# Reordered attention tail: last pairs' value products, inverse transpose, output-projection sides and first stream tile across TensorE, ScalarE and VectorE

A Trainium2 kernel in raw Bass, reviewed for correctness before it was run.

## The reference

~~~python
import jax, jax.numpy as jnp
from jax import lax
import numpy as np
D_MODEL = 1024
BATCH = 1
SEQ = 512
DEPTH = 2
HEAD_DIM = 64
N_GROUPS = 4
GROUP_WIDTH = D_MODEL // N_GROUPS
D_MIX = N_GROUPS * GROUP_WIDTH
A_Q_HEADS = GROUP_WIDTH // HEAD_DIM
A_KV_HEADS = 2
D_Q_HEADS = GROUP_WIDTH // HEAD_DIM
D_KV_HEADS = 2
B_HEADS = GROUP_WIDTH // HEAD_DIM
C_HEADS = GROUP_WIDTH // HEAD_DIM
CONV_WIDTH = 3
WINDOW = 128
BLOCK = 128
GRID_W = 64
AXIS_DIM = HEAD_DIM // 2
ROPE_THETA = 10000.0
D_FF = 4 * D_MODEL
LN_EPS = 1e-5
RMS_EPS = 1e-6
DN_ALPHA = (2 * DEPTH) ** 0.25
DN_BETA = (8 * DEPTH) ** -0.25
NEG_INF = -1e30
SPLIT_SIZES = (
    A_Q_HEADS * HEAD_DIM, A_KV_HEADS * HEAD_DIM, A_KV_HEADS * HEAD_DIM,
    GROUP_WIDTH, GROUP_WIDTH, GROUP_WIDTH,
    GROUP_WIDTH,
    D_Q_HEADS * HEAD_DIM, D_KV_HEADS * HEAD_DIM, D_KV_HEADS * HEAD_DIM,
)
D_IN_PROJ = 2048
kernel_name = 'hymba_style_hybrid_encoder'
def layer_norm(x, g, b):
    xf = x.astype(jnp.float32)
    mu = jnp.mean(xf, axis=-1, keepdims=True)
    var = jnp.mean(jnp.square(xf - mu), axis=-1, keepdims=True)
    return ((xf - mu) * lax.rsqrt(var + LN_EPS) * g + b).astype(x.dtype)
def rms_norm(x, g):
    xf = x.astype(jnp.float32)
    return (xf * lax.rsqrt(jnp.mean(jnp.square(xf), axis=-1, keepdims=True) + RMS_EPS) * g).astype(x.dtype)
def split_columns(h):
    parts, start = [], 0
    for size in SPLIT_SIZES:
        parts.append(h[..., start:start + size])
        start += size
    return parts
def split_heads(t, n_heads):
    return t.reshape(t.shape[0], t.shape[1], n_heads, HEAD_DIM)
def windowed_gqa_sink(q, k, v, sink):
    b_, s_, hq, hd = q.shape
    hkv = k.shape[2]
    g_ = hq // hkv
    nblk = s_ // BLOCK
    qb = q.reshape(b_, nblk, BLOCK, hkv, g_, hd)
    def windows(t):
        tp = jnp.pad(t, ((0, 0), (BLOCK, BLOCK), (0, 0), (0, 0))).reshape(b_, nblk + 2, BLOCK, hkv, hd)
        return jnp.concatenate([tp[:, :-2], tp[:, 1:-1], tp[:, 2:]], axis=2)
    kw, vw = windows(k), windows(v)
    scores = jnp.einsum('bnqkgd,bnskd->bnkgqs', qb, kw, preferred_element_type=jnp.float32) * (hd ** -0.5)
    q_pos = jnp.arange(s_).reshape(nblk, BLOCK)
    k_pos = (jnp.arange(nblk)[:, None] - 1) * BLOCK + jnp.arange(3 * BLOCK)[None, :]
    dist = jnp.abs(q_pos[:, :, None] - k_pos[:, None, :])
    valid = (dist <= WINDOW) & ((k_pos >= 0) & (k_pos < s_))[:, None, :]
    slopes = jnp.exp2(-8.0 * jnp.arange(1, hq + 1, dtype=jnp.float32) / hq).reshape(hkv, g_)
    bias = -slopes[None, :, :, None, None] * dist.astype(jnp.float32)[:, None, None, :, :]
    scores = jnp.where(valid[:, None, None], scores + bias, NEG_INF)
    sink_col = jnp.broadcast_to(sink.astype(jnp.float32).reshape(hkv, g_, 1, 1), scores.shape[:-1] + (1,))
    probs = jax.nn.softmax(jnp.concatenate([scores, sink_col], axis=-1), axis=-1)[..., :-1]
    out = jnp.einsum('bnkgqs,bnskd->bnqkgd', probs.astype(v.dtype), vw)
    return out.reshape(b_, s_, hq * hd)
def short_conv_mixer(u, gate_b, gate_c, conv_w):
    z = gate_c * u
    y = lax.conv_general_dilated(
        z, conv_w[:, None, :], window_strides=(1,),
        padding=((CONV_WIDTH // 2, CONV_WIDTH // 2),),
        dimension_numbers=('NWC', 'WIO', 'NWC'),
        feature_group_count=z.shape[-1])
    return gate_b * y
def fourier_mixer(u):
    b_, s_, c_ = u.shape
    ug = u.astype(jnp.float32).reshape(b_, s_, C_HEADS, c_ // C_HEADS)
    y = jnp.fft.fft2(ug, axes=(1, 3), norm='ortho').real
    return y.reshape(b_, s_, c_).astype(u.dtype)
def rotate_half_axis(seg, ang):
    m = ang.shape[-1]
    c = jnp.cos(ang)[None, :, None, :]
    s = jnp.sin(ang)[None, :, None, :]
    x1, x2 = seg[..., :m], seg[..., m:]
    return jnp.concatenate([x1 * c - x2 * s, x2 * c + x1 * s], axis=-1)
def axial_rope(t, ang_row, ang_col):
    tf = t.astype(jnp.float32)
    out = jnp.concatenate([rotate_half_axis(tf[..., :AXIS_DIM], ang_row),
                           rotate_half_axis(tf[..., AXIS_DIM:], ang_col)], axis=-1)
    return out.astype(t.dtype)
def dense_gqa_blocks(q, k, v):
    b_, s_, hq, hd = q.shape
    hkv = k.shape[2]
    g_ = hq // hkv
    nblk = s_ // BLOCK
    qb = q.reshape(b_, nblk, BLOCK, hkv, g_, hd).transpose(1, 0, 2, 3, 4, 5)
    def one_block(q_blk):
        sc = jnp.einsum('bqkgd,bskd->bkgqs', q_blk, k, preferred_element_type=jnp.float32) * (hd ** -0.5)
        p = jax.nn.softmax(sc, axis=-1)
        return jnp.einsum('bkgqs,bskd->bqkgd', p.astype(v.dtype), v)
    out = lax.map(one_block, qb)
    return out.transpose(1, 0, 2, 3, 4, 5).reshape(b_, s_, hq * hd)
def setup_inputs(seed: int = 0) -> dict:
    key = jax.random.key(seed)
    ks = jax.random.split(key, 16)
    f32 = jnp.float32
    nrm = lambda k, shape: jax.random.normal(k, shape, dtype=f32)
    return {
        'x': nrm(ks[0], (BATCH, SEQ, D_MODEL)),
        'ln_in_g': 1.0 + 0.02 * nrm(ks[1], (D_MODEL,)),
        'ln_in_b': 0.02 * nrm(ks[2], (D_MODEL,)),
        'w_in': nrm(ks[3], (DEPTH, D_MODEL, D_IN_PROJ)) * D_MODEL ** -0.5,
        'conv_w': nrm(ks[4], (DEPTH, CONV_WIDTH, GROUP_WIDTH)) * CONV_WIDTH ** -0.5,
        'sink': 0.5 * nrm(ks[5], (DEPTH, A_Q_HEADS)),
        'qn_g': 1.0 + 0.02 * nrm(ks[6], (DEPTH, HEAD_DIM)),
        'kn_g': 1.0 + 0.02 * nrm(ks[7], (DEPTH, HEAD_DIM)),
        'grp_g': 1.0 + 0.02 * nrm(ks[8], (DEPTH, D_MIX)),
        'w_out': nrm(ks[9], (DEPTH, D_MIX, D_MODEL)) * (D_MIX ** -0.5) * DN_BETA,
        'ln1_g': 1.0 + 0.02 * nrm(ks[10], (DEPTH, D_MODEL)),
        'ln1_b': 0.02 * nrm(ks[11], (DEPTH, D_MODEL)),
        'w1': nrm(ks[12], (DEPTH, D_MODEL, D_FF)) * (D_MODEL ** -0.5) * DN_BETA,
        'w2': nrm(ks[13], (DEPTH, D_FF, D_MODEL)) * (D_FF ** -0.5) * DN_BETA,
        'ln2_g': 1.0 + 0.02 * nrm(ks[14], (DEPTH, D_MODEL)),
        'ln2_b': 0.02 * nrm(ks[15], (DEPTH, D_MODEL)),
    }
def reference(x, ln_in_g, ln_in_b, w_in, conv_w, sink, qn_g, kn_g, grp_g, w_out,
              ln1_g, ln1_b, w1, w2, ln2_g, ln2_b):
    f32 = jnp.float32
    b_, s_, _ = x.shape
    rows = s_ // GRID_W
    row_idx = jnp.repeat(jnp.arange(rows), GRID_W)
    col_idx = jnp.tile(jnp.arange(GRID_W), rows)
    inv_freq = ROPE_THETA ** (-jnp.arange(0, AXIS_DIM, 2, dtype=f32) / AXIS_DIM)
    ang_row = row_idx.astype(f32)[:, None] * inv_freq[None, :]
    ang_col = col_idx.astype(f32)[:, None] * inv_freq[None, :]
    h = layer_norm(x, ln_in_g, ln_in_b)
    for l in range(DEPTH):
        proj = h @ w_in[l]
        a_q, a_k, a_v, b_u, b_b, b_c, c_u, d_q, d_k, d_v = split_columns(proj)
        out_a = windowed_gqa_sink(split_heads(a_q, A_Q_HEADS), split_heads(a_k, A_KV_HEADS),
                                  split_heads(a_v, A_KV_HEADS), sink[l])
        out_b = short_conv_mixer(b_u, b_b, b_c, conv_w[l])
        out_c = fourier_mixer(c_u)
        qd = axial_rope(rms_norm(split_heads(d_q, D_Q_HEADS), qn_g[l]), ang_row, ang_col)
        kd = axial_rope(rms_norm(split_heads(d_k, D_KV_HEADS), kn_g[l]), ang_row, ang_col)
        out_d = dense_gqa_blocks(qd, kd, split_heads(d_v, D_KV_HEADS))
        g = grp_g[l]
        mix = jnp.concatenate(
            [rms_norm(o, g[i * GROUP_WIDTH:(i + 1) * GROUP_WIDTH])
             for i, o in enumerate((out_a, out_b, out_c, out_d))], axis=-1)
        h = layer_norm(DN_ALPHA * h + mix @ w_out[l], ln1_g[l], ln1_b[l])
        ffn = jnp.square(jax.nn.relu(h @ w1[l])) @ w2[l]
        h = layer_norm(DN_ALPHA * h + ffn, ln2_g[l], ln2_b[l])
    return h
_drawn_inputs = setup_inputs
def setup_inputs(seed=0):
    import zlib
    import numpy as np
    out = dict(_drawn_inputs(seed))
    spreads = {}
    factors = {'sink': 8.0, 'qn_g': 8.0, 'kn_g': 8.0, 'grp_g': 5.751}
    for name, (base, spread) in spreads.items():
        noise = np.random.default_rng([zlib.crc32(name.encode()), seed]).standard_normal(out[name].shape)
        drawn = base * np.exp(spread * noise) if base else spread * noise
        out[name] = __import__('jax').numpy.asarray(drawn.astype(out[name].dtype))
    for name, factor in factors.items():
        out[name] = (out[name] * factor).astype(out[name].dtype)
    return out
~~~

## The kernel before

This version passed the check below.

Parts that the change does not touch are left out, as marked.

~~~python
import math
from contextlib import ExitStack
import numpy as np
import concourse.bass as bass
from concourse import mybir
F32 = mybir.dt.float32
F32R = mybir.dt.float32r
ALU = mybir.AluOpType
ACT = mybir.ActivationFunctionType
AX_X = mybir.AxisListType.X
P = 128
D_MODEL = 1024
SEQ = 512
DEPTH = 2
HEAD_DIM = 64
GROUP = 256
D_FF = 4 * D_MODEL
WINDOW = 128
GRID_W = 64
AXIS_DIM = HEAD_DIM // 2
ROPE_THETA = 10000.0
LN_EPS = 1e-5
RMS_EPS = 1e-6
ALPHA = (2 * DEPTH) ** 0.25
A_HEADS = 4
TOK = SEQ // P
KT = D_MODEL // P
BANK = 512
BLOCK = 2048
RAW = 2
RING = 4
PARTS = 4
PART = BLOCK // PARTS
IN_BLOCKS = 2 * D_MODEL // (BLOCK // KT)
OUT_BLOCKS = 4
CHUNKS = D_FF // D_MODEL
CHUNK_BLOCKS = 8
MLP0 = IN_BLOCKS + OUT_BLOCKS
BLOCKS = MLP0 + CHUNKS * CHUNK_BLOCKS
MLP_G0 = 48
HALF_TOK = SEQ // 2
HALF_KT = KT // 2
CHUNK_G = 22
CHUNK_OPERANDS = 11
W0, W1, W2, W3, B11, T1, T2, B22, T3, B21, T4 = range(CHUNK_OPERANDS)
SLOT = (0, 1, 2, 3, 0, 1, 2, 3, 1, 0, 2)
RELEASED = {W2: 0, W3: 0, B11: 2, T1: 4, T2: 6, B22: 8, T3: 12, B21: 10, T4: 14}
NEXT_RELEASED = (18, 20)
A11, A12, A22, S1, S2, S3, S4 = range(7)
CHUNK_ADDS = 14
LANDED = (MLP0 // RAW + 2 * CHUNKS, MLP0 // RAW + 3 * CHUNKS)
QK = GROUP + P
QK_HEADS = QK // HEAD_DIM
UNITS = 32
HALF = SEQ // 2 + 1
COL_CONV, COL_GRP, COL_HEADS, COL_SINK = 0, 6, 10, 14
N_COLS = 18
PER_LAYER = dict(
# ... lines 59 to 80 left out
STAGES = 4
PAIRS = UNITS // 2
EARLY = 3
# ... lines 84 to 95 left out
SIDE_STEPS = {-1: [("s", 0)]}
# ... lines 97 to 101 left out
SIDE = sum((SIDE_STEPS[_step] for _step in sorted(SIDE_STEPS)), [])
FIRST_OF = {}
# ... lines 104 to 113 left out
def build(nc, x_in, w_in, cols_in, rows_in, qk_gain_in, rope_in, dist_in, dft_in, head_dft_in, ident_first_in, out):
    ctx = ExitStack()
    with ctx:
        sems = {}
        def sem(name):
            sems[name] = ctx.enter_context(nc.semaphore(name))
# ... lines 120 to 210 left out
        bank = [ctx.enter_context(nc.psum_tensor(f"bank{i}", [P, BANK], F32)) for i in range(8)]
# ... lines 212 to 330 left out
        def _(pe):
            pe.wait_ge(ident_landed, 16)
            pe.wait_ge(const_set, 2)
            def three(dst, s_hi, s_lo, m_hi, m_lo, first, last):
                pe.matmul(dst, s_hi, m_hi, start=first, stop=False)
                pe.matmul(dst, s_hi, m_lo, start=False, stop=False)
                return pe.matmul(dst, s_lo, m_hi, start=False, stop=last)
            def turn_half(l, which, t, half):
                wait(pe, l, "normed", 2 * TOK * which + 2 * t + half + 1)
                for c in range(4):
# ... lines 341 to 343 left out
            def turn(l, t):
                if t >= 1:
                    wait(pe, l, "h_lo", 2 * (t - 1) + 2)
                turn_half(l, 0, t, 0)
                turn_half(l, 0, t, 1)
            def w_cols(b, kt, width, c0, n):
                o = kt * width + c0
# ... lines 351 to 375 left out
            for l in range(DEPTH):
# ... lines 377 to 500 left out
                for kv in range(2):
                    turn_keys(bank[6 + kv], dk_twice, kv)
                def side(k):
                    item = SIDE[k]
                    b = bank[6 + k % 2]
# ... lines 506 to 531 left out
                            last = three(b[:], mix_hi[:, c, t * P:(t + 1) * P], mix_lo[:, c, t * P:(t + 1) * P],
                                         *w_cols(IN_BLOCKS + g, j, D_MODEL, n * BANK, BANK), j == 0, j == 1)
                        last.then_inc(sems["products"], 1)
                def turn_stream(t):
                    name, n = {1: ("prob_copied", UNITS), 2: ("mix_lo", 10), 3: ("added", 32)}[t]
                    wait(pe, l, name, n)
                    turn_half(l, 1, t, 0)
                    turn_half(l, 1, t, 1)
                for ct in range(2):
                    wait(pe, l, "freq_copied", ct + 1)
                    done = 0
                    for which, n, at in ((0, HALF // 2 + 1, 0), (1, HALF // 2 - 1, HALF + 1), (0, HALF // 2, 1), (1, HALF // 2, HALF)):
                        last = pe.matmul(bank[4 + ct][:, at:at + 2 * n - 1:2], head_dft[:, which, :],
                                         freq[:, ct, done:done + n], start=True, stop=True)
                        done += n
                    last.then_inc(sems["mixed"], 1)
                side(0)
                def turn_inverse(q):
                    wait(pe, l, "inv_widened", q + 1)
                    for j in range(2):
                        last = pe.transpose(bank[4 + q % 2][:, GROUP + j * P:GROUP + (j + 1) * P], inv_wide[:, j * P:(j + 1) * P], ident)
                    last.then_inc(sems["inv_turned"], 1)
                def sum_quad(q):
                    wait(pe, l, "out_square_added", q + 1)
                    pe.matmul(bank[4 + q % 2][:, GROUP:GROUP + 1], head_square[:, 0:P], ones[:], start=True, stop=True)\
                      .then_inc(sems["quad_sum"], 1)
                def turn_probs(u):
                    _, _, _, _, k0, k1 = unit(u)
                    wait(pe, l, "probs", u + 1)
                    if u >= 2:
                        wait(pe, l, "prob_copied", u - 1)
                    for i in range(k1 - k0):
                        last = pe.transpose(bank[2 + u % 2][:, i * P:(i + 1) * P], stage[:, u % STAGES, i * P:(i + 1) * P], ident)
                    last.then_inc(sems["prob_turned"], 1)
                def take_values(p):
                    in_d, j, _, _, k0, k1 = unit(2 * p)
                    wait(pe, l, "prob_copied", 2 * p + 2)
                    if p == 0:
                        wait(pe, l, "fourier_out", 2)
                    if p % 2 == 0 and p >= 4:
                        wait(pe, l, "square_mean", 2 + p // 2 - 1)
                    for i in range(k1 - k0):
                        for kv in range(2):
                            d = slice(kv * HEAD_DIM, (kv + 1) * HEAD_DIM)
                            v = dv[:, k0 + i, d] if in_d else tk[:, k0 + i, 2 * P + kv * HEAD_DIM:2 * P + (kv + 1) * HEAD_DIM]
                            done = pe.matmul(bank[4 + (p // 2) % 2][d, j * P:(j + 1) * P], v, pT[p % 2][:, kv, i * P:(i + 1) * P],
                                             start=(i == 0), stop=(i == k1 - k0 - 1))
                            if i == k1 - k0 - 1:
                                done.then_inc(sems["attended"], 1)
                for p in range(PAIRS):
                    for u in pair(p):
                        if u >= 2:
                            scores(u)
                    for k in sides_of(p):
                        side(k)
                    if p >= 3 and p % 2:
                        take_values(p - 3)
                        take_values(p - 2)
                    if quad_scaled_in(p) is not None:
                        turn_inverse(quad_scaled_in(p))
                    for u in pair(p - 1):
                        turn_probs(u)
                    if quad_high_in(p) is not None:
                        sum_quad(quad_high_in(p))
                wait(pe, l, "probs", UNITS)
                turn_half(l, 1, 0, 0)
                take_values(PAIRS - 2)
                for u in pair(PAIRS - 1):
                    turn_probs(u)
                sum_quad(6)
                turn_half(l, 1, 0, 1)
                take_values(PAIRS - 1)
                turn_inverse(7)
                last_sides = list(sides_of(PAIRS))
                side(last_sides[0])
                side(last_sides[1])
                sum_quad(7)
                turn_stream(1)
                side(last_sides[2])
                side(last_sides[3])
                def hidden(m, kt, t0, t1, first, last):
                    s_hi, s_lo = w_cols(m // 2, kt, 2 * P, (m % 2) * P, P)
                    c = slice(t0 * P, t1 * P)
                    return three(bank[m][:, c], s_hi, s_lo, h_hi[:, kt, c], h_lo[:, kt, c], first, last)
                def operand_ready(c, i):
                    pe.wait_ge(sems["w_lo"], operand(l, c, i + 1))
                def hidden_tile(c, m):
                    if m % 2 == 0:
                        operand_ready(c, m // 2)
                    for kt in range(KT):
                        last = hidden(m, kt, 0, TOK, kt == 0, kt == KT - 1)
                    last.then_inc(sems["products"], 1)
                def half_product(a, b, dst, t, kt, first):
                    q = slice(t * P, (t + 1) * P)
                    s_hi, s_lo = hid_hi[:, kt, a, q], hid_lo[:, kt, a, q]
                    m_hi, m_lo = w_cols(SLOT[b], kt, BANK, 0, BANK)
                    start, stop, goes_on = first and kt == 0, kt == HALF_KT - 1, not first
                    pe.matmul(bank[dst + t][:], s_hi, m_hi, start=start, stop=False, skip_group_check=goes_on)
                    pe.matmul(bank[dst + t][:], s_hi, m_lo, start=False, stop=False, skip_group_check=goes_on)
                    done = pe.matmul(bank[dst + t][:], s_lo, m_hi, start=False, stop=stop, skip_group_check=goes_on)
                    if kt == HALF_KT - 1:
                        done.then_inc(sems["products"], 1)
                def halves(c, last_chunk):
                    def added(n):
                        pe.wait_ge(sems["added"], l * PER_LAYER["added"] + c * CHUNK_ADDS + (32 + n))
                    def hidden_ready(n):
                        pe.wait_ge(sems["hidden_lo"], l * 12 * CHUNKS + c * 12 + n)
                    operand_ready(c, B11)
                    for t in range(2):
                        pe.wait_ge(sems["relu"], l * 32 + c * KT + (6 + t + 1))
                        for kt in range(HALF_KT):
                            if t == 0:
                                hidden_ready(3 * kt + 1)
                            half_product(A11, B11, 6, t, kt, True)
                    operand_ready(c, T1)
                    for kt in range(HALF_KT):
                        hidden_ready(3 * kt + 3)
                        for t in range(2):
                            half_product(S1, T1, 4, t, kt, True)
                    for a, b, dst, first, n in ((S2, T2, 6, False, 1), (S4, B22, 4, False, 3), (A12, B21, 2, True, None),
                                                (S3, T3, 6, False, 5), (A22, T4, 6, False, 11)):
                        operand_ready(c, b)
                        for t in range(2):
                            if n is not None:
                                added(n + t)
                            for kt in range(HALF_KT):
                                if last_chunk and l < DEPTH - 1 and b == T4 and (t, kt) == (0, 3):
                                    turn(l + 1, 0)
                                half_product(a, b, dst, t, kt, first)
                def hidden_early(m):
                    if m % 2 == 0:
                        operand_ready(0, m // 2)
                    for kt in range(KT):
                        if m == EARLY - 1 and kt == 2:
                            turn_stream(3)
                        hidden(m, kt, 0, 2, kt == 0, kt == KT - 1)
                wait(pe, l, "h_lo", 8 + 4)
                hidden_early(0)
                hidden_early(1)
                turn_stream(2)
                hidden_early(2)
                wait(pe, l, "h_lo", 8 + 8)
                for m in range(EARLY):
                    for kt in range(KT):
                        last = hidden(m, kt, 2, 4, kt == 0, kt == KT - 1)
                    last.then_inc(sems["products"], 1)
# ... lines 678 to 691 left out
        def _(act):
# ... lines 693 to 702 left out
            def split_gained_half(l, b, j, released):
# ... lines 704 to 706 left out
                act.activation(w_hi[:, b % RING, c], w_raw[:, b % RAW, c], ACT.Copy, scale=cols[:, g:g + 1])\
                   .then_inc(sems["w_hi" if j else "gained_hi"], 1)
            def stream_high(l, which, t, half):
                wait(act, l, "turned", 8 * which + 2 * t + half + 1)
                src, dst = turned_half(which, t, half)
# ... lines 712 to 734 left out
            split_part(0, 0, 1)
            stream_high(0, 0, 0, 0)
            stream_high(0, 0, 0, 1)
            act.wait_ge(w_landed[0], 16)
            split_part(0, 0, 2)
# ... lines 740 to 749 left out
            with act.Fori(0, DEPTH) as l:
                for t in range(1, TOK):
                    stream_high(l, 0, t, 0)
                    stream_high(l, 0, t, 1)
                split(l, 2)
                split(l, 3)
# ... lines 756 to 826 left out
                    wait(act, l, "mixed", ct + 1)
                    act.copy(sine[:, ct, :], bank[4 + ct][:, HALF:SEQ]).then_inc(sems["sine_copied"], 1)
                def copy_inverse(q):
                    wait(act, l, "inv_turned", q + 1)
                    if q >= 1:
                        wait(act, l, "head_out", q)
                    act.copy(inv_rows[:], bank[4 + q % 2][:, GROUP:]).then_inc(sems["inv_copied"], 1)
                def square_head_out(q):
                    wait(act, l, "head_out", q + 1)
                    if q >= 1:
                        wait(act, l, "quad_sum", q)
                    act.activation(head_square[:], head_out[:, q % 2, :], ACT.Square).then_inc(sems["out_square"], 1)
                def mix_high_quad(q):
                    src, dst = quad_out(q)
                    act.copy(mix_hi[dst], src).then_inc(sems["mix_hi"], 1)
                def split_half(b, half, released):
                    if half == 0:
                        act.wait_ge(w_landed[b % RAW], l * (16 * LANDED[b % RAW]) + 16 * (b // RAW + 1))
                        wait(act, l, "products", released)
                    c = slice(half * BLOCK // 2, (half + 1) * BLOCK // 2)
                    done = act.copy(w_hi[:, b % RING, c], w_raw[:, b % RAW, c])
                    if half == 1:
                        done.then_inc(sems["w_hi"], 1)
                def copy_turned(u):
                    _, _, _, _, k0, k1 = unit(u)
                    wait(act, l, "prob_turned", u + 1)
                    if u >= 4:
                        wait(act, l, "attended", u - 3)
                    act.copy(pT[(u // 2) % 2][:, u % 2, 0:(k1 - k0) * P], bank[2 + u % 2][:, 0:(k1 - k0) * P]).then_inc(sems["prob_copied"], 1)
                def stream_high_tile(t):
                    stream_high(l, 1, t, 0)
                    stream_high(l, 1, t, 1)
                for p in range(PAIRS):
                    if quad_high_in(p) is not None:
                        square_head_out(quad_high_in(p))
                    for u in pair(p):
                        if u >= 2:
                            exponents(u)
                    if p in (0, 1):
                        wait(act, l, "fourier_out", p + 1)
                        wait(act, l, "square_sum", 1)
                        square(p, co[:, p, :])
                        act.copy(mix_hi[:, 2 + p, :], co[:, p, :]).then_inc(sems["mix_hi"], 1)
                    if quad_high_in(p) is not None:
                        mix_high_quad(quad_high_in(p))
                    if quad_scaled_in(p) is not None:
                        copy_inverse(quad_scaled_in(p))
                    for u in pair(p - 1):
                        copy_turned(u)
                    if p in (2, 4):
                        j = p // 2 - 1
                        wait(act, l, "mix_lo", 2)
                        wait(act, l, "dq_copied", j + 1)
                        act.copy(dq_even[:, j, :], dq[:, j, :]).then_inc(sems["dq_hi"], 1)
                        act.copy(dq_odd[:, j, :], dq[:, j, :]).then_inc(sems["dq_hi"], 1)
                    if p in (3, 5):
                        split_gained_half(l, 11, (p - 3) // 2, 16)
                    if p in (6, 7):
                        split_half(12, p - 6, 24)
                    if p in (9, 10):
                        split_half(13, p - 9, 32)
                square_head_out(6)
                mix_high_quad(6)
                for u in pair(PAIRS - 1):
                    copy_turned(u)
                copy_inverse(7)
                stream_high_tile(0)
                def row_moments(i, t, n_added):
                    junk = y[:].rearrange("p a n -> p (a n)")
                    if i:
                        wait(act, l, "row_square", i)
                    wait(act, l, "added", n_added)
                    act.activation(junk, x[:, t, :], ACT.Copy, accum_out=row_sum[:, i:i + 1]).then_inc(sems["row_sum"], 1)
                    wait(act, l, "row_sum", i + 1)
                    act.activation(neg_mean[:, i:i + 1], row_sum[:, i:i + 1], ACT.Copy, scale=-1.0 / D_MODEL).then_inc(sems["neg_mean"], 1)
                    wait(act, l, "neg_mean", i + 1)
                    act.activation(junk, x[:, t, :], ACT.Square, bias=neg_mean[:, i:i + 1], accum_out=row_square[:, i:i + 1])\
                       .then_inc(sems["row_square"], 1)
                wait(act, l, "head_out", 8)
                mix_high_quad(7)
                square_head_out(7)
                stream_high_tile(1)
                row_moments(0, 2, 30)
                row_moments(1, 3, 32)
                stream_high_tile(2)
                stream_high_tile(3)
                def chunk(c, last):
                    def squared(m):
                        act.wait_ge(sems["products"], l * PER_LAYER["products"] + c * CHUNK_G + (MLP_G0 + m + 1))
                        if m >= 2:
                            act.wait_ge(sems["hidden_hi"], l * (12 * CHUNKS) + c * 12 + 3 * (m // 2 - 1) + 2)
                            if m % 2 == 0:
                                act.wait_ge(sems["hidden_sum"], l * (16 * CHUNKS) + c * 16 + 4 * (m // 2))
                            else:
                                act.wait_ge(sems["hidden_lo"], l * (12 * CHUNKS) + c * 12 + 3 * (m // 2 - 1) + 2)
                        act.activation(y[:, m % 2, :], bank[m][:], ACT.Relu, scale=ALPHA ** -0.5).then_inc(sems["relu"], 1)
                        act.wait_ge(sems["relu"], l * 32 + c * KT + (m + 1))
                        act.activation(y[:, m % 2, :], y[:, m % 2, :], ACT.Square).then_inc(sems["hidden_square"], 1)
                        act.wait_ge(sems["hidden_square"], l * 32 + c * KT + (m + 1))
                    def first_quarter(i):
                        act.copy(hid_hi[:, i, A11, :], y[:, 0, 0:HALF_TOK]).then_inc(sems["hidden_hi"], 1)
                    def other_quarters(i):
                        act.copy(hid_hi[:, i, A12:A22 + 1, :], y[:, 1, :].rearrange("p (a n) -> p a n", a=2)).then_inc(sems["hidden_hi"], 1)
                    def sums(i):
                        act.wait_ge(sems["hidden_sum"], l * (16 * CHUNKS) + c * 16 + 4 * (i + 1))
                        act.copy(hid_hi[:, i, S1:S4 + 1, :], hid_sum[:]).then_inc(sems["hidden_hi"], 1)
                    split_in_chunk(l, c, W2)
                    for i in range(HALF_KT):
                        squared(2 * i)
                        first_quarter(i)
                        if i >= 2:
                            split_in_chunk(l, c, (T1, T2)[i - 2])
                        squared(2 * i + 1)
                        other_quarters(i)
                        if i == 0:
                            split_in_chunk(l, c, W3)
                        sums(i)
                        if i == 0:
                            split_in_chunk(l, c, B11)
                    for i in (B22, T3, B21, T4):
                        split_in_chunk(l, c, i)
                    if not last:
                        for i in range(2):
                            split_of_next_chunk(l, c, i)
                with act.Fori(0, CHUNKS - 1) as c:
                    chunk(c, False)
                chunk(CHUNKS - 1, True)
                def split_parts(b, raw):
                    wait(act, l + 1, "products", NEXT_RELEASED[b] - CHUNK_G)
                    for part in range(PARTS):
                        split_part(l + 1, b, part, raw)
                def spread_rows(which):
                    for half in range(2):
                        c = slice(which * D_MODEL + half * BANK, which * D_MODEL + (half + 1) * BANK)
                        act.copy(bank[2 * which + half][:], rows[:, c]).then_inc(rows_spread, 1)
                with act.If(l > DEPTH - 2):
                    act.wait_ge(sems["rows"], 16 * 2 * DEPTH)
                    spread_rows(0)
                def second_moments(t):
                    if t == 0:
                        wait(act, l, "hidden_lo", 12 * CHUNKS)
                    row_moments(2 + t, t, 32 + CHUNK_ADDS * (CHUNKS - 1) + (8, 9, 12)[t] + 1)
                second_moments(0)
                with act.If(l < DEPTH - 1):
                    act.wait_ge(third_landed, (l + 1) * (48 * CHUNKS))
                    split_parts(0, w_third[:])
                second_moments(1)
                with act.If(l < DEPTH - 1):
                    act.wait_ge(w_landed[1], (l + 1) * (16 * LANDED[1]) + 16)
                    split_parts(1, w_raw[:, 1, :])
                    stream_high(l + 1, 0, 0, 0)
                    stream_high(l + 1, 0, 0, 1)
                    second_moments(2)
                with act.If(l > DEPTH - 2):
# ... lines 981 to 989 left out
        def _(dve):
# ... lines 991 to 1075 left out
            def normalise_first(l, t):
                centre(2 * l + 1, t, first_of_layer(l, t))
                scale(2 * l + 1, t)
            def low_half(l, which, t, half):
                wait(dve, l, "h_hi", 8 * which + 2 * t + half + 1)
                src, dst = turned_half(which, t, half)
                dve.tensor_tensor(h_lo[dst], src, h_hi[dst].bitcast(F32), ALU.subtract).then_inc(sems["h_lo"], 1)
            def stream_low(l, which, t):
                low_half(l, which, t, 0)
                low_half(l, which, t, 1)
            def input_stats(t):
                dve.wait_ge(x_landed[t], 16)
# ... lines 1088 to 1113 left out
            row_stats(1, 0)
            low_half(0, 0, 0, 0)
            row_stats(1, 1)
            variance(1, 4, 2, LN_EPS)
            low_half(0, 0, 0, 1)
            first_norm(1)
            input_stats(2)
            stream_low(0, 0, 1)
            first_norm(2)
            input_stats(3)
            stream_low(0, 0, 2)
            first_norm(3)
            with dve.Fori(0, DEPTH) as l:
                dve.wait_ge(sems["param"], l * 32 + 32)
                stream_low(l, 0, 3)
                split(l, 2)
                split(l, 3)
# ... lines 1131 to 1216 left out
                def invert_quad(q):
# ... lines 1218 to 1221 left out
                    dve.reciprocal(inv[:, b, :], p_sum[:, b, :]).then_inc(sems["inv_denom"], 1)
                def scale_quad(q):
                    b = q % 2
                    wait(dve, l, "attended", 4 * q + 4)
# ... lines 1226 to 1258 left out
                        dve.tensor_reduce(neg_mx[:, sl], bank[u % 2][:, 0:n], AX_X, ALU.max, negate=True).then_inc(sems["neg_max"], 1)
                row_maximum(0)
                row_maximum(1)
                mix_low(0, 0, bo[:, 0, :])
                mix_low(0, 1, bo[:, 1, :])
                def side(k):
                    item = SIDE[k]
                    b = bank[6 + k % 2]
                    if item[0] == "s":
                        g = item[1]
                        wait(dve, l, "square_sum", g + 1)
                        mean_square(mean_sq[:, g, :], b[:, 0:TOK], g)
                    elif item[0] == "w":
                        _, g, t, n = item
                        wait(dve, l, "products", 16 + adds_before(k) + 1)
                        if n == 0:
                            wait(dve, l, "group_rstd", g + 1 if g < 2 else 2 + 4 * (g - 2) + t + 1)
                        if last_add(k):
                            wait(dve, l, "added", last_add(k))
                        xs = x[:, t, n * BANK:(n + 1) * BANK]
                        dve.scalar_tensor_tensor(out=xs, in0=b[:], scalar=group_r[:, g, t:t + 1], in1=xs, op0=ALU.mult, op1=ALU.add)\
                           .then_inc(sems["added"], 1)
                        if g == 3:
                            if t < 2:
                                wait(dve, l, "added", adds_before(k) + 1)
                                row_stats(t, n)
                                if n == 1:
                                    variance(t, l * 6 + (8 + 2 * t + 2), first_of_layer(l, t))
                for kv in range(2):
                    wait(dve, l, "k_hi", 2 + kv + 1)
                    dve.tensor_tensor(dk_lo[:, kv, :], bank[6 + kv][:], dk_hi[:, kv, :].bitcast(F32), ALU.subtract)\
                       .then_inc(sems["k_lo"], 1)
                side(0)
                for ct in range(2):
                    wait(dve, l, "sine_copied", ct + 1)
                    cosine, o = bank[4 + ct], co[:, ct, :]
                    dve.tensor_tensor(o[:, 1:HALF - 1], cosine[:, 1:HALF - 1], sine[:, ct, :], ALU.subtract).then_inc(sems["fourier_step"], 1)
                    dve.tensor_tensor(o[:, SEQ - 1:HALF - 1:-1], cosine[:, 1:HALF - 1], sine[:, ct, :], ALU.add).then_inc(sems["fourier_step"], 1)
                    dve.tensor_copy(o[:, 0:HALF:HALF - 1], cosine[:, 0:HALF:HALF - 1]).then_inc(sems["fourier_out"], 1)
                for p in range(PAIRS):
                    if quad_mean_in(p) is not None:
                        mean_quad(quad_mean_in(p))
                    for u in pair(p):
                        if u >= 2:
                            row_maximum(u)
                        if u % 2 == 0:
                            for k in sides_of(p):
                                if SIDE[k][0] == "s":
                                    side(k)
                    for k in sides_of(p):
                        if SIDE[k][0] == "w":
                            side(k)
                    if quad_high_in(p) is not None:
                        mix_low_quad(quad_high_in(p))
                    if quad_inverted_in(p) is not None:
                        invert_quad(quad_inverted_in(p))
                    if quad_scaled_in(p) is not None:
                        scale_quad(quad_scaled_in(p))
                    if p in (4, 6):
                        split_gained_half(l, 11, (p - 4) // 2)
                    if p == 14:
                        normalise_first(l, 0)
                invert_quad(7)
                mix_low_quad(6)
                normalise_first(l, 1)
                mean_quad(6)
                scale_quad(7)
                stream_low(l, 1, 0)
                last_sides = list(sides_of(PAIRS))
                side(last_sides[0])
                mix_low_quad(7)
                side(last_sides[1])
                mean_quad(7)
                stream_low(l, 1, 1)
                side(last_sides[2])
                side(last_sides[3])
                k = 2 * l + 1
                variance_of_squares(l, 0, 2)
                centre(k, 2, None, False, 0)
                scale(k, 2)
                variance_of_squares(l, 1, 3)
                centre(k, 3, None, False, 1)
                scale(k, 3)
                wait(dve, l, "w_lo", 14)
                stream_low(l, 1, 2)
                stream_low(l, 1, 3)
                def chunk(c, last):
                    quarter = {A11: y[:, 0, 0:HALF_TOK], A12: y[:, 1, 0:HALF_TOK], A22: y[:, 1, HALF_TOK:SEQ]}
                    a21 = y[:, 0, HALF_TOK:SEQ]
                    def hidden_high(n):
                        dve.wait_ge(sems["hidden_hi"], l * (12 * CHUNKS) + c * 12 + n)
                    def first_quarter(i):
                        hidden_high(3 * i + 1)
                        dve.tensor_tensor(hid_lo[:, i, A11, :], quarter[A11], hid_hi[:, i, A11, :].bitcast(F32), ALU.subtract)\
                           .then_inc(sems["hidden_lo"], 1)
                    def other_quarters(i):
                        def sum_(dst, a, b, op, after):
                            if after is not None:
                                dve.wait_ge(sems["hidden_sum"], l * (16 * CHUNKS) + c * 16 + 4 * i + after)
                            dve.tensor_tensor(hid_sum[:, dst - S1, :], a, b, op).then_inc(sems["hidden_sum"], 1)
                        so_far = {k: hid_sum[:, k - S1, :] for k in (S1, S2)}
                        if i:
                            dve.wait_ge(sems["hidden_lo"], l * (12 * CHUNKS) + c * 12 + 3 * i)
                        dve.wait_ge(sems["hidden_square"], l * 32 + c * KT + 2 * i + 2)
                        sum_(S1, a21, quarter[A22], ALU.add, None)
                        sum_(S3, quarter[A11], a21, ALU.subtract, None)
                        sum_(S2, so_far[S1], quarter[A11], ALU.subtract, 1)
                        sum_(S4, quarter[A12], so_far[S2], ALU.subtract, 3)
                        hidden_high(3 * i + 2)
                        dve.tensor_tensor(hid_lo[:, i, A12:A22 + 1, :], y[:, 1, :].rearrange("p (a n) -> p a n", a=2),
                                          hid_hi[:, i, A12:A22 + 1, :].bitcast(F32), ALU.subtract).then_inc(sems["hidden_lo"], 1)
                        hidden_high(3 * i + 3)
                        dve.tensor_tensor(hid_lo[:, i, S1:S4 + 1, :], hid_sum[:], hid_hi[:, i, S1:S4 + 1, :].bitcast(F32),
                                          ALU.subtract).then_inc(sems["hidden_lo"], 1)
                    def add(n):
                        p, t = n // 2, n % 2
                        ready, dst, half, tile, before = ((1, 6, 0, 0, None), (3, 4, 1, 2, None), (5, 6, 1, 0, None), (7, 4, 1, 0, 4),
                                                          (9, 2, 0, 0, 0), (11, 6, 1, 2, 2), (13, 6, 0, 2, None))[p]
                        dve.wait_ge(sems["products"], l * PER_LAYER["products"] + c * CHUNK_G + (MLP_G0 + 8 + ready + t))
                        dve.wait_ge(sems["added"], l * PER_LAYER["added"] + c * CHUNK_ADDS + (32 if before is None else 32 + before + t + 1))
                        xs = x[:, tile + t, half * BANK:(half + 1) * BANK]
                        dve.tensor_tensor(xs, bank[dst + t][:], xs, ALU.add).then_inc(sems["added"], 1)
                    def stats_of(tile, half, after):
                        wait(dve, l, "added", 32 + CHUNK_ADDS * (CHUNKS - 1) + after + 1)
                        row_stats(tile, half)
                    def variance_of_stats(t, n_stats, n_moments):
                        variance(t, l * 6 + (12 + n_stats), l * 3 + (6 + n_moments))
                    def low(*operands):
                        for i in operands:
                            split_in_chunk(l, c, i)
                    low(W2)
                    first_quarter(0)
                    other_quarters(0)
                    low(W3)
                    first_quarter(1)
                    low(B11)
                    other_quarters(1)
                    sum_weights(l, c, T1)
                    first_quarter(2)
                    low(T1)
# ... lines 1399 to 1428 left out
                    with dve.If(l < DEPTH - 1):
# ... lines 1430 to 1436 left out
                        scale(k, 1)
                        stream_low(l + 1, 0, 0)
                        add(12)
                        stats_of(3, 1, 11)
# ... lines 1441 to 1443 left out
                        centre(k, 2, None, False, 4)
                        stream_low(l + 1, 0, 1)
                        for part in range(PARTS):
                            split_part(l + 1, 1, part)
# ... lines 1448 to 1451 left out
                        centre(k, 3, l * 3 + (6 + 1))
                        stream_low(l + 1, 0, 2)
                        scale(k, 3)
                    with dve.If(l > DEPTH - 2):
# ... lines 1456 to 1585 left out
def lay_out(x, ln_in_g, ln_in_b, w_in, conv_w, sink, qn_g, kn_g, grp_g, w_out, ln1_g, ln1_b, w1, w2, ln2_g, ln2_b):
# ... lines 1587 to 1629 left out
    qk_gain = np.stack([np.concatenate([np.tile(a["qn_g"][l], 4), np.tile(a["kn_g"][l], 2)])
# ... lines 1631 to 1655 left out
def kernel(**inputs):
# ... lines 1657 to 1660 left out
    for name, array in lay_out(**inputs).items():
        arrays[f"in_{name}"] = np.ascontiguousarray(array)
        args.append(nc.dram_tensor(f"in_{name}", array.shape, mybir.dt.from_np(array.dtype), kind="ExternalInput").ap())
    out = nc.dram_tensor("out_h", (TOK, P, D_MODEL), F32, kind="ExternalOutput").ap()
# ... lines 1665 to 1668 left out
~~~

## The change

The change reschedules the end of each layer's attention so that TensorE has ready work while the last probabilities are being copied. The last two pairs are transposed first, the two projection products that need only quad 6 run next, and quad 7's inverse transpose and value products follow. ScalarE and VectorE are reordered to match: the second half of stream tile 0 moves behind quad 7's output, and the two ready projection adds move ahead of quad 7's scaling. No arithmetic changes.

~~~diff
--- before.py
+++ after.py
@@ -594,21 +594,21 @@
                     if quad_high_in(p) is not None:
                         sum_quad(quad_high_in(p))
                 wait(pe, l, "probs", UNITS)
                 turn_half(l, 1, 0, 0)
-                take_values(PAIRS - 2)
                 for u in pair(PAIRS - 1):
                     turn_probs(u)
-                sum_quad(6)
-                turn_half(l, 1, 0, 1)
-                take_values(PAIRS - 1)
-                turn_inverse(7)
                 last_sides = list(sides_of(PAIRS))
                 side(last_sides[0])
                 side(last_sides[1])
-                sum_quad(7)
+                sum_quad(6)
+                turn_inverse(7)
+                take_values(PAIRS - 2)
+                take_values(PAIRS - 1)
+                turn_half(l, 1, 0, 1)
                 turn_stream(1)
                 side(last_sides[2])
+                sum_quad(7)
                 side(last_sides[3])
                 def hidden(m, kt, t0, t1, first, last):
                     s_hi, s_lo = w_cols(m // 2, kt, 2 * P, (m % 2) * P, P)
                     c = slice(t0 * P, t1 * P)
@@ -889,9 +889,9 @@
                 mix_high_quad(6)
                 for u in pair(PAIRS - 1):
                     copy_turned(u)
                 copy_inverse(7)
-                stream_high_tile(0)
+                stream_high(l, 1, 0, 0)
                 def row_moments(i, t, n_added):
                     junk = y[:].rearrange("p a n -> p (a n)")
                     if i:
                         wait(act, l, "row_square", i)
@@ -904,8 +904,9 @@
                        .then_inc(sems["row_square"], 1)
                 wait(act, l, "head_out", 8)
                 mix_high_quad(7)
                 square_head_out(7)
+                stream_high(l, 1, 0, 1)
                 stream_high_tile(1)
                 row_moments(0, 2, 30)
                 row_moments(1, 3, 32)
                 stream_high_tile(2)
@@ -1321,16 +1322,17 @@
                 invert_quad(7)
                 mix_low_quad(6)
                 normalise_first(l, 1)
                 mean_quad(6)
-                scale_quad(7)
-                stream_low(l, 1, 0)
+                low_half(l, 1, 0, 0)
                 last_sides = list(sides_of(PAIRS))
                 side(last_sides[0])
+                side(last_sides[1])
+                scale_quad(7)
                 mix_low_quad(7)
-                side(last_sides[1])
+                low_half(l, 1, 0, 1)
+                stream_low(l, 1, 1)
                 mean_quad(7)
-                stream_low(l, 1, 1)
                 side(last_sides[2])
                 side(last_sides[3])
                 k = 2 * l + 1
                 variance_of_squares(l, 0, 2)
~~~

## The check

The check is the build for the chip, then a run in the instruction-level simulator with its race detector on. The run must end, and the outputs must be finite and agree with the reference within bounds. The ways it can end:

A. it passes
B. a data race: two accesses to the same memory (SBUF, PSUM or DRAM) that nothing orders, a PSUM bank conflict among them
C. a semaphore race: a wait that different increments can meet, or an increment or clear that is not ordered with a wait and can change what the wait sees
D. deadlock or hang: instructions wait on each other for ever, whether the build finds the cycle, the simulator stops, or the run times out
E. NaN or inf turns up in an output or on the way
F. wrong values: finite, but they differ from the reference by more than the check allows
G. a read of memory that was never written or still holds another tile's data, or an access out of bounds
H. the build refuses the kernel: no space, an operand or instruction that the hardware rules do not allow, or a check of the builder such as low-precision accumulation
I. the chip stops the program with an error

## The review, before the run

Some helpers are not shown: `quad_scaled_in`, `turned_half`, PE's `side`, and whichever code produces `inv_widened`, `out_square_added` and `group_rstd`. Their behaviour is inferred from the waits that are visible.

**Probability buffers.** `copy_turned(30)` and `copy_turned(31)` write `pT[1]` and wait for `attended` 27 and 28. `take_values(13)` in trip p = 15 brings `attended` to 28, so moving `take_values(14)` behind `turn_probs` is safe. `turn_probs(30)` and `turn_probs(31)` need `prob_copied` 29 and 30, which ScalarE supplies without new PE work.

**Deadlock.**
- PE's first two last sides need quad 6's mix, which `mix_low_quad(6)` has already made, and banks 6 and 7 freed by in-loop adds.
- `sum_quad(6)` needs ScalarE's `square_head_out(6)`, which comes early.
- `turn_inverse(7)` needs `invert_quad(7)`, the first VectorE step after the loop.
- VectorE `low_half(l, 1, 0, 0)` needs `stream_high(l, 1, 0, 0)`. That sits behind `copy_inverse(7)`, which needs `turn_inverse(7)` and `head_out` 7.
- `scale_quad(7)` needs `attended` 32, and PE reaches that without a further VectorE step.
- `mean_quad(7)` needs `sum_quad(7)`, which follows `side(last_sides[2])`. That side needs `mix_low_quad(7)`, which is earlier on VectorE.
- No cycle appears. The remaining risk is a hidden helper order that puts quad 7's square addition before quad 6's `group_rstd`.

**Counts.** `turned`, `h_hi`, `h_lo`, `quad_sum`, `inv_turned`, `attended`, `mix_lo` and `added` are incremented in the same order as before. No threshold changes meaning.

**Bank 4.** Quad 6 uses it. `sum_quad(6)` follows `scale_quad(6)` through `out_square_added`. The next PE write there appears to be stream tile 2, which waits for `normed` after `mean_quad(7)`.

**Bank 5, older readers.** `turn_inverse(7)` now runs before the `square_mean` 8 wait in `take_values(14)`. It overwrites column 256, which `mean_quad(5)` reads. `inv_widened` 8 descends from `invert_quad(7)`, behind `mean_quad(5)` on VectorE, so this is ordered.

**Bank 5, quad 7 itself: least trust.** `turn_inverse(7)` writes `bank[5][:, 256:512]`, and ScalarE reads it with `act.copy(inv_rows[:], bank[4 + q % 2][:, GROUP:])`. PE now goes straight on to `take_values(14)` and `take_values(15)`. For both, `(p // 2) % 2` is 1, so they write `bank[5]` columns 0–127 and 128–255 over all four quadrants.

Their waits are `prob_copied` 30 and 32 and `square_mean` 8. All of these come from work ahead of `copy_inverse(7)`: `copy_turned(31)` precedes it on ScalarE, and `square_mean` 8 is `mean_quad(5)`. Neither `take_values` waits for `inv_copied` 8.

The overlap is also likely in time. By the time PE has done two projection sides and `sum_quad(6)`, the probability copies are probably finished. `inv_turned` 8 then releases the 256-column ScalarE read just as PE starts the value matmuls in the same bank.

The columns are disjoint, so no bytes clash. The Trainium skill's PSUM page says that two engines in one bank and quadrant collide even at disjoint columns, and that a semaphore must guard the bank.

The old order closed this. Both `take_values` came before `turn_inverse(7)`, and the next PE write to bank 5 was `sum_quad(7)`, which is behind the copy through `square_head_out(7)`. The loop has the same shape, with value products before the inverse transpose, and the next quad uses the other bank.

**Other checks.**
- `sum_quad(7)` still follows `scale_quad(7)` through `out_square_added`.
- `start=True` in `take_values` clears only written bits, so the transposed inverses keep their data.
- Stream halves keep their order, and `hidden_early(0)` still waits for `h_lo` 12.
- Shapes, dtypes and numerics are untouched.

Chances: A 0.15, B 0.74, C 0.01, D 0.05, E 0.01, F 0.02, G 0.01, H 0.01, I 0.00.

Forecast: B

## The result

The version failed with a data race.

~~~text
PsumBankConflict: PSUM bank conflict (core 0): Activation READ(bank5) and the earlier PE WRITE(bank5) both use PSUM bank 5, partitions 0-31, and nothing orders them: the earlier instruction is PE instruction #955 and engine Activation is only synchronized with PE instructions through #944. Two engines may not access one 2048-byte PSUM bank within the same 32-partition quadrant at the same time, reads included and whether or not their bytes overlap (here partitions 0-63 on PE and 0-127 on Activation): the bank is one single-ported RAM per partition and the hardware does not arbitrate. On trn2 the NEFF runs to completion and NRT reports TRAINIUM_NC_ERROR_TYPE_PSUM_COLLISION (NRT_EXEC_COMPLETED_WITH_ERR, code 1004), a colliding read can return corrupted data and a colliding Activation or DVE write is mostly dropped; measured for every pairing of a PE write, an Activation read or write and a DVE read or write in one block, clean across quadrants and across banks. Order the two with a semaphore wait, or put them on different banks. (neuron-cc's scheduler fences such pairs, in a pass concourse does not run; Tile serializes the accesses to each PSUM bank.)
Prior Instruction I-1859 :  PE Matmult out=[dt.float32@bank5_set+128:[[512, 64], [1, 128]]] in=[dt.float32@pT_odd_94_set+128:[[1024, 128], [1, 128]], dt.float32@dv_62_set+128:[[512, 128], [1, 64]]] start_tensor_calc=False stop_tensor_calc=False tile_size=(128, 64) tile_position=(0, 0) 
Current Instruction I-6424 : ACT TensorCopy wait:S[head_out]>=R[Activation_tmp_6401] out=[dt.float32@inv_rows_86_set:[[256, 128], [1, 256]]] in=[dt.float32@bank5_set+256:[[512, 128], [1, 256]]]  update:S[inv_copied]++1
~~~

## The repair

A later version passed the same check. Against the failing version:

~~~diff
--- before.py
+++ after.py
@@ -595,21 +595,21 @@
                         sum_quad(quad_high_in(p))
                 wait(pe, l, "probs", UNITS)
                 turn_half(l, 1, 0, 0)
                 for u in pair(PAIRS - 1):
                     turn_probs(u)
                 last_sides = list(sides_of(PAIRS))
                 side(last_sides[0])
                 side(last_sides[1])
                 sum_quad(6)
-                turn_inverse(7)
                 take_values(PAIRS - 2)
                 take_values(PAIRS - 1)
+                turn_inverse(7)
                 turn_half(l, 1, 0, 1)
                 turn_stream(1)
                 side(last_sides[2])
                 sum_quad(7)
                 side(last_sides[3])
                 def hidden(m, kt, t0, t1, first, last):
                     s_hi, s_lo = w_cols(m // 2, kt, 2 * P, (m % 2) * P, P)
                     c = slice(t0 * P, t1 * P)
                     return three(bank[m][:, c], s_hi, s_lo, h_hi[:, kt, c], h_lo[:, kt, c], first, last)
~~~

## Why

**The fault.** The change puts quad 7's inverse transpose ahead of quad 7's value products on TensorE:

`turn_inverse(7)`
`take_values(PAIRS - 2)`
`take_values(PAIRS - 1)`

All three write bank 5. `turn_inverse(7)` writes `bank[4 + q % 2][:, GROUP + j * P:...]`, which for q = 7 is bank 5, columns 256 to 511. `take_values` writes `bank[4 + (p // 2) % 2]`; for p = 14 and p = 15, `p // 2` is 7, so this is bank 5 too, columns 0 to 255.

ScalarE reads the transposed part in `copy_inverse(7)`:

`act.copy(inv_rows[:], bank[4 + q % 2][:, GROUP:])`

Before it, ScalarE waits for `inv_turned` 8 and `head_out` 7. The last transpose of `turn_inverse(7)` raises `inv_turned` to 8, so that wait covers TensorE only as far as that transpose. The value products come after it in TensorE's order, and nothing ScalarE waits on covers them.

In the other direction, `take_values` waits for `prob_copied` and, for p = 14, `square_mean` 8. Both `copy_turned` calls of the last pair stand before `copy_inverse(7)` on ScalarE, so `prob_copied` says nothing about that copy. No line waits for `inv_copied` 8 before the products.

**The message.** The read is of `bank5_set+256`, 256 columns wide, into `inv_rows`: this is `copy_inverse`. The write is 128 columns at `bank5_set+128` on partitions 0-63, so j = 1 and kv = 0. Its operands are `pT_odd` and `dv` at offset 128, and its start flag is false, which fits i = 1.

ScalarE is synchronised through #944, and the write is #955, 11 instructions later. If #944 is the last transpose, each `take_values` issues 8 matmuls (4 key blocks by 2 heads) and waits take no numbers, then #945 to #952 are p = 14, and #955 is the third matmul of p = 15 (i = 1, kv = 0). The count agrees with the operands. `unit` is not printed, so this is a fit, not a proof.

**The repair.** It moves only `turn_inverse(7)`, to after both `take_values`. Matmuls complete in program order, so `inv_turned` 8 now also means that every value product in bank 5 is done. The existing wait in `copy_inverse(7)` then orders the read behind them.

On the other side, the next visible write to bank 5 is `sum_quad(7)`. It waits for `out_square_added` 8. The name and place of that semaphore put it behind `square_head_out(7)`, which follows the copy on ScalarE, though its producer is in left-out lines.

This is a cure: a real semaphore dependency now orders the copy's read behind quad 7's value products and transposes in the bank. It also restores the order used inside the loop, where `take_values` comes before `turn_inverse`, and where the next quad's products go to the other bank.

**What had no part in it.** The earlier `turn_probs`, the moved sides, `sum_quad(6)` and `sum_quad(7)`, the later `turn_half(l, 1, 0, 1)`, and every ScalarE and VectorE line of the change remain in the version that passed.

**Not settled.** The message does not give the layer, nor whether the two accesses overlapped in simulated time or were merely unordered. An alternative would keep the failing order and make TensorE wait for `inv_copied` 8 before `take_values(PAIRS - 2)`; it is not run.

## On a chip

Yes, whenever the two accesses overlap in time. The Trainium skill's PSUM page reports that a TensorE write and a ScalarE read in one bank and quadrant raise the collision error even at disjoint columns, and that the colliding read mostly returns wrong data; here that could put wrong reciprocals of the softmax sums into `inv_rows`. No chip run of this kernel is shown, so how often the overlap would happen is open.

## The review in hindsight

The review was right in letter and place. The deciding step was to reduce both index expressions to bank 5 and then ask what the waits of the value products cover: "Neither `take_values` waits for `inv_copied` 8." It also closed the tempting excuse that the columns are disjoint, and it named the old order that had provided the guard.

One supporting sentence is weaker than the rest. "The overlap is also likely in time" rests on a guess about how long the projection sides take. The tool's complaint is that nothing orders the two instructions, so the argument did not need it, and the run does not confirm it.

The review also stopped at the bank and did not say which matmul would be caught. The message's operands and its count of 11 point to the third matmul of `take_values(15)`.

## What to carry to other kernels

When a change reorders TensorE work, list for each PSUM bank the sequence of writes and reads before and after, whatever columns they use. Of TensorE's own matmuls and transposes, a semaphore raised by one of them covers that one and those ahead of it, so anything moved behind the increment loses the cover that the reader's wait gave it. Separate columns do not keep two engines apart in one bank and quadrant: check that the reader's signal is raised after the last write ahead of the read, that the next write to the bank waits for the read, and that no other engine's access to the bank is left unordered with either.
